# A change to a kernel

A Trainium2 kernel in raw Bass. Each change is traced through the code before it is run; then its result is given, and at the end why.

## The inputs

From the reference program:

~~~python
D_MODEL = 1024
BATCH = 1
SEQ = 512
DEPTH = 1
CHUNK = 64
MEM_LEN = 256
HEAD_DIM = 64
SB_HEADS = 8
SB_WIDTH = SB_HEADS * HEAD_DIM
POOL_WINDOWS = (2, 4, 8, 16)
POOL_GROUPS = 4
POOL_GROUP_DIM = 64
POOL_WIDTH = POOL_GROUPS * POOL_GROUP_DIM
X_HEADS = 4
X_WIDTH = X_HEADS * HEAD_DIM
N_BRANCH = 3
IN_COLS = 3 * SB_WIDTH + POOL_WIDTH + X_WIDTH + N_BRANCH * D_MODEL
Q_BLOCK = 128
N_GROUPS = 4
EXPERTS_PER_GROUP = 4
N_EXPERTS = N_GROUPS * EXPERTS_PER_GROUP
TOP_K = 2
EXPERT_FF = 512
EPS = 1e-6
kernel_name = "stickbreak_pool_memxattn_hiermoe_trunk"
_drawn_inputs = setup_inputs
def setup_inputs(seed: int = 0) -> dict:
    key = jax.random.key(seed)
    ks = jax.random.split(key, 24)
    f = jnp.float32
    L, D = DEPTH, D_MODEL
    def nrm(k, shape, fan_in):
        return jax.random.normal(k, shape, f) * (fan_in ** -0.5)
    def gain(k, shape):
        return 1.0 + 0.02 * jax.random.normal(k, shape, f)
    return {
        "x": jax.random.normal(ks[0], (BATCH, SEQ, D), f),
        "mem": jax.random.normal(ks[1], (BATCH, MEM_LEN, D), f),
        "norm_mix": gain(ks[2], (L, D)),
        "norm_mem": gain(ks[3], (L, D)),
        "w_in": nrm(ks[4], (L, D, IN_COLS), D),
        "w_pool": nrm(ks[5], (L, POOL_GROUPS, POOL_GROUP_DIM, POOL_GROUP_DIM), POOL_GROUP_DIM),
        "pool_scale": gain(ks[6], (L, POOL_WIDTH)),
        "w_kv_mem": nrm(ks[7], (L, D, 2 * X_WIDTH), D),
        "w_up_sb": nrm(ks[8], (L, SB_WIDTH, D), SB_WIDTH),
        "w_up_pool": nrm(ks[9], (L, POOL_WIDTH, D), POOL_WIDTH),
        "w_up_x": nrm(ks[10], (L, X_WIDTH, D), X_WIDTH),
        "w_out": nrm(ks[11], (L, D, D), D),
        "norm_ffn": gain(ks[12], (L, D)),
        "w_group": nrm(ks[13], (L, D, N_GROUPS), D),
        "b_group": 0.01 * jax.random.normal(ks[14], (L, N_GROUPS), f),
        "w_router": nrm(ks[15], (L, D, N_EXPERTS), D),
        "b_router": 0.01 * jax.random.normal(ks[16], (L, N_EXPERTS), f),
        "w_gate": nrm(ks[17], (L, N_EXPERTS, D, EXPERT_FF), D),
        "w_up": nrm(ks[18], (L, N_EXPERTS, D, EXPERT_FF), D),
        "w_down": nrm(ks[19], (L, N_EXPERTS, EXPERT_FF, D), EXPERT_FF),
        "norm_final": gain(ks[20], (D,)),
    }
def setup_inputs(seed=0):
    import zlib
    import numpy as np
    out = dict(_drawn_inputs(seed))
    spreads = {}
    factors = {'norm_mix': 2.848,
     'norm_mem': 8.0,
     'pool_scale': 11.289,
     'b_group': 35.248,
     'b_router': 52.688,
     'norm_final': 8.689,
     'norm_ffn': 8.0}
    for name, (base, spread) in spreads.items():
        noise = np.random.default_rng([zlib.crc32(name.encode()), seed]).standard_normal(out[name].shape)
        drawn = base * np.exp(spread * noise) if base else spread * noise
        out[name] = __import__('jax').numpy.asarray(drawn.astype(out[name].dtype))
    for name, factor in factors.items():
        out[name] = (out[name] * factor).astype(out[name].dtype)
    return out
~~~

## The kernel

This version passes the check below. Parts that the changes do not touch are left out, as marked.

~~~python
from contextlib import ExitStack
import concourse.bass as bass
from concourse import mybir
F32 = mybir.dt.float32
F32R = mybir.dt.float32r
BF16 = mybir.dt.bfloat16
I32 = mybir.dt.int32
U32 = mybir.dt.uint32
ALU = mybir.AluOpType
ACT = mybir.ActivationFunctionType
AX_X = mybir.AxisListType.X
P = 128
# ... lines 13 to 15 left out
D = 1024
S = 512
MEM = 256
# ... lines 19 to 24 left out
NG, EPG, NE, FF = 4, 4, 16, 512
KD = D // P
TB = S // P
MB = MEM // P
COL_K, COL_V, COL_U, COL_QX, COL_G = 512, 1024, 1536, 1792, 2048
SCALE = DH ** -0.5
OVER = (2 * S - 1) // P
TILES = NE + OVER
SLOT_TILES = TILES + 1
NO_ROW = 4 * S
CW = 2048
SPLIT = 3
RAW = 3
RAW_MOE = 12
RAW_OVER = 6
# ... lines 40 to 46 left out
C_OUT = C_MERGE + PER_DP * (KD // 2)
C_MOE = C_OUT + 4
PER_E = 6
C_OVER = C_MOE + PER_E * NE
DIRECT = 4
assert PER_DP % SPLIT == 0 and PER_E % SPLIT == 0 and RAW_MOE == 2 * PER_E and NE % 2 == 0
ZOFF = {0: 0, 1: 512, 3: 896, 2: 1024}
ZN = {sb: S - P * sb for sb in range(TB)}
ZW = 1280
# ... lines 56 to 62 stand in the diff
    at["end"] = o
    return at
def build_trunk(nc, x, mem, norm_mix, norm_mem, w_in, w_pool, pool_scale, w_kv_mem, w_up_sb,
# ... lines 66 to 71 left out
    def sb(name, shape, dt, region, offset=None):
        size = 1
        for n in shape[1:]:
            size *= n
        size *= 2 if dt == BF16 else 4
        if offset is None:
            offset = cursor.get(region, 0)
            cursor[region] = offset + (size + 31) // 32 * 32
        return nc.alloc_sbuf_tensor_at(name, shape, dt, offset=at[region] + offset)
    KB = 1024
# ... lines 82 to 97 left out
    rstd = sb("rstd", [P, 16], F32, "const")
# ... lines 99 to 101 left out
    nmx = sb("nmx", [P, 2, 8], F32, "const")
    den = sb("den", [P, 2, 8], F32, "const")
# ... lines 104 to 110 stand in the diff
    tile_i = sb("tile_i", [P, 2 * TB], I32, "const")
    tab = sb("tab", [P, 8], I32, "const")
    before = sb("before", [P, NE, NE], F32, "const")
    base_c = sb("base_c", [P, NE], F32, "const")
    slot_no = sb("slot_no", [P, P], I32, "const")
# ... lines 116 to 120 left out
    tile_no = sb("tile_no", [P, SLOT_TILES], I32, "const")
    id_block = sb("id_block", [P, 2 * TB], F32, "const")
    id_row = sb("id_row", [P, 2 * TB], F32, "const")
    y_row = sb("y_row", [P, SLOT_TILES], I32, "const")
# ... lines 125 to 130 stand in the diff
    assert cursor["const"] <= at["ring_hi"] - at["const"], cursor
    ring_hi = sb("ring_hi", [P, SPLIT, CW], F32R, "ring_hi", 0)
    ring_lo = sb("ring_lo", [P, SPLIT, CW], F32R, "ring_lo", 0)
    raw_a = sb("raw_a", [P, RAW, CW], F32, "raw", 0)
    hT_hi = sb("hT_hi", [P, KD, S], F32R, "m", 0)
# ... lines 136 to 180 left out
    x2 = sb("x2", [P, TB, D], F32, "m", 0)
# ... lines 182 to 200 left out
    xe = [sb("xe0", [P, D], F32, "m", 56 * KB), sb("xe1", [P, D], F32, "t", 24 * KB)]
    xT_f = sb("xT_f", [P, D], F32, "m", 32 * KB)
    xT_hi = sb("xT_hi", [P, D], F32R, "m", 32 * KB)
    xT_lo = sb("xT_lo", [P, D], F32R, "m", 36 * KB)
    silu_g = sb("silu_g", [P, FF], F32, "m", 40 * KB)
    act_e = sb("act_e", [P, FF], F32, "m", 42 * KB)
# ... lines 207 to 213 stand in the diff
    def bank(b, n=1):
        return ps[:, 512 * b:512 * (b + n)]
    GATE_BANK = ((6, 2), (0, 1), (4, 5))
# ... lines 217 to 223 stand in the diff
        def sem(name):
            sems[name] = ctx.enter_context(nc.semaphore(name))
            return sems[name]
# ... lines 227 to 233 left out
        raw_full = [sem(f"raw_full{s}") for s in range(RAW_MOE)]
        hi_ready = sem("hi_ready")
        lo_ready = sem("lo_ready")
# ... lines 237 to 295 left out
        x2_ready = sem("x2_ready")
# ... lines 297 to 316 left out
        h2_out = sem("h2_out")
        pool_free = sem("pool_free")
# ... lines 319 to 324 stand in the diff
        xe_l = sem("xe_l")
        silu_ready = sem("silu_ready")
        act_ready = sem("act_ready")
        at_ps = sem("at_ps")
        at_h = sem("at_h")
        at_l = sem("at_l")
        y_a = sem("y_a")
# ... lines 332 to 339 stand in the diff
        def raw_slot(c):
            c0 = c[0]
            if c0 < C_MOE:
                return raw_a[:, c0 % RAW, :], raw_full[c0 % RAW]
            s = (c0 - C_MOE) % RAW_MOE if c0 < C_OVER else (c0 - C_OVER) % RAW_OVER
            return raw_moe[s], raw_full[s]
        def raw_count(c):
            c0, i, per = c
# ... lines 348 to 357 left out
        def split_count(c, less=0):
            n = upto(c, less)
            return n - DIRECT if c[0] >= C_MOE + DIRECT else n
        def upto(c, less=0):
            c0, i, per = c
            n = c0 + 1 - less
            return n if i is None else n + i * per
        def split_hi(act, c, width=CW):
            buf, full = raw_slot(c)
            act.wait_ge(full, raw_count(c))
            if C_MOE + DIRECT <= c[0] < C_MOE + DIRECT + SPLIT and c[1] is None:
                act.wait_ge(chunk_used, C_MOE)
            elif c[0] >= SPLIT or c[1] is not None:
                act.wait_ge(chunk_used, upto(c, SPLIT))
            act.activation(ring_hi[:, c[0] % SPLIT, 0:width], buf[:, 0:width], ACT.Copy).then_inc(hi_ready, 1)
        def split_lo(dve, c, width=CW):
            buf, _ = raw_slot(c)
            s = c[0] % SPLIT
            dve.wait_ge(hi_ready, split_count(c))
            dve.tensor_tensor(ring_lo[:, s, 0:width], buf[:, 0:width],
                              ring_hi[:, s, 0:width].bitcast(F32), ALU.subtract).then_inc(lo_ready, 1)
        def K(c0, i=None, per=0):
            return (c0, i, per)
# ... lines 381 to 386 left out
        def three(pe, out_ap, l_hi, l_lo, r_hi, r_lo, start, stop):
            pe.matmul(out_ap, l_hi, r_hi, start=start, stop=False, skip_group_check=True)
            pe.matmul(out_ap, l_hi, r_lo, start=False, stop=False, skip_group_check=True)
            return pe.matmul(out_ap, l_lo, r_hi, start=False, stop=stop, skip_group_check=True)
        @block.sync
        def _(sp):
# ... lines 393 to 413 left out
            sp.wait_ge(lo_ready, C_VM - RAW + 1)
            load(K(C_VM), [((0, CW, KD), rows(wkv, 0, KD, XW, 2 * XW))])
            def load_pair(pr):
                sp.wait_ge(lo_ready, C_PAIR[pr] - RAW + 1)
                load(K(C_PAIR[pr]), [((0, 1024, KD), rows(win, 0, KD, pr * P, pr * P + P)),
                                     ((1024, 2048, KD), rows(win, 0, KD, COL_K + pr * P, COL_K + pr * P + P))])
            def load_v(half):
                sp.wait_ge(lo_ready, C_V[half] - RAW + 1)
                c0 = COL_V + 256 * half
# ... lines 423 to 429 left out
            with sp.Fori(0, KD // 2) as dp:
                branch_col = sp.snap(dp * 256)
                for g in range(3):
                    c = K(C_MERGE + g, dp, PER_DP)
                    sp.wait_ge(lo_ready, upto(c, RAW))
                    col = COL_G + g * D
                    load(c, [((0, CW, KD), win[:, bass.ds(dp * 256 + col, 256)].rearrange("(k p) n -> p k n", p=P))])
                for j, (w, kk) in enumerate(((w_up_sb, 4), (w_up_pool, 2), (w_up_x, 2))):
                    c = K(C_MERGE + 3 + j, dp, PER_DP)
                    sp.wait_ge(lo_ready, upto(c, RAW))
                    sp.sem_inc(sp_free, 1)
                    load(c, [((0, kk * 256, kk), w[0][:, bass.ds(branch_col, 256)].rearrange("(k p) n -> p k n", p=P))])
            for i in range(4):
                half, kh = divmod(i, 2)
                sp.wait_ge(lo_ready, C_OUT + i - RAW + 1)
                load(K(C_OUT + i), [((0, CW, 4), rows(w_out[0], 4 * kh, 4 * kh + 4, half * 512, half * 512 + 512))])
            def expert_in(c, i, e):
                k0 = 2 * i * P
                load(c, [((0, CW // 2, 2), w_gate[0, e, k0:k0 + 2 * P, :].rearrange("(k p) n -> p k n", p=P)),
                         ((CW // 2, CW, 2), w_up[0, e, k0:k0 + 2 * P, :].rearrange("(k p) n -> p k n", p=P))])
            def expert_out(c, i, e):
                k0 = 2 * i * P
                load(c, [((0, CW, 2), w_down[0, e, k0:k0 + 2 * P, :].rearrange("(k p) n -> p k n", p=P))])
            def in_flight(c):
                c = K(c[0] - IN_FLIGHT, c[1], c[2])
                sp.sem_inc(sp_free, 1)
                sp.wait_ge(raw_slot(c)[1], raw_count(c))
                sp.sem_inc(sp_free, 1)
            for i in range(4):
                if i < RAW:
                    last = max(c for c in range(C_MOE) if c % RAW == i)
                    sp.wait_ge(lo_ready, last + 1)
# ... lines 462 to 471 left out
            def raw_free(c):
                if c[1] is None and c[0] - RAW_MOE < C_MOE + DIRECT:
                    after(sp, K(c[0] - RAW_MOE))
                else:
                    sp.wait_ge(lo_ready, split_count(c, RAW_MOE))
# ... lines 477 to 490 left out
            with sp.Fori(0, NE // 2 - 2) as j:
                for n in range(2):
# ... lines 493 to 498 left out
                    for i in range(2):
# ... lines 500 to 502 left out
                        expert_out(c, i, e + 3)
            for i in range(2):
                c = K(C_OVER - 2 + i)
# ... lines 506 to 523 stand in the diff
            sp.wait_ge(out_done, 16 * TB)
        @block.gpsimd
        def _(pool):
# ... lines 527 to 558 left out
            step(pool.iota(tile_no[:, :], pattern=[[1, SLOT_TILES]], base=0, channel_multiplier=0))
            step(pool.iota(id_block[:, :], pattern=[[0, 2], [2 * P, TB]], base=-NO_ROW, channel_multiplier=0,
                           allow_small_or_imprecise_dtypes=True))
# ... lines 562 to 568 stand in the diff
            pool.dma_start(wr[:, :, 0:NG], w_group[0].rearrange("(k p) n -> p k n", p=P)).then_inc(small_in, 16)
            pool.dma_start(wr[:, :, NG:NG + NE], w_router[0].rearrange("(k p) n -> p k n", p=P)).then_inc(small_in, 16)
            pool.dma_start(bias_bc[:, 0:NG], b_group[0:1, :].broadcast_to([P, NG])).then_inc(small_in, 16)
            pool.dma_start(bias_bc[:, NG:NG + NE], b_router[0:1, :].broadcast_to([P, NE])).then_inc(small_in, 16)
            pool.wait_ge(av_ps, HEADS)
            pool.dma_start(gffn_bc[:, :], norm_ffn[0:1, :].broadcast_to([P, D])).then_inc(gffn_in, 16)
            after(pool, K(C_OUT - 1))
            pool.dma_start(x2[:, :, :], x[0].rearrange("(t p) d -> p t d", p=P)).then_inc(xres_in, 16)
# ... lines 577 to 582 stand in the diff
            pool.wait_ge(xe_clear, 2)
            pool.wait_ge(h2_out, 16 * TB)
            pool.wait_ge(rows_ready, 1)
            def x_load(tile, b, n):
                if n is not None:
                    pool.wait_ge(xe_ps, 2 * n)
                    pool.sem_inc(pool_free, 1)
                pool.tensor_copy(x_col[b][:, :], x_row[:, bass.ds(tile, 1)]).then_inc(x_col_set, 1)
                pool.wait_ge(x_col_set, tile)
                pool.sem_inc(pool_free, 1)
# ... lines 593 to 636 stand in the diff
                act.wait_ge(ss_ready, n)
                act.activation(std[:, cols], ss[:, cols], ACT.Sqrt, scale=1.0 / D, bias=eps_c[:, :]) \
# ... lines 639 to 649 left out
            act.activation(ring_hi[:, 0, 0:1024], raw_a[:, 0, 0:1024], ACT.Copy).then_inc(qx_half, 1)
            act.wait_ge(raw_full[0], FULL)
            act.activation(ring_hi[:, 0, 1024:CW], raw_a[:, 0, 1024:CW], ACT.Copy).then_inc(hi_ready, 1)
            act.wait_ge(gains_ready, 1)
            for k in range(KD):
                act.wait_ge(hT_ps, k + 1)
                act.activation(hT_hi[:, k, :], bank(k), ACT.Copy,
                               scale=gains[:, k:k + 1]).then_inc(hT_h, 1)
# ... lines 658 to 664 left out
            def proj_hi(c0, dst, src):
                after(act, K(c0))
                act.activation(dst, src, ACT.Copy).then_inc(proj_h, 1)
            proj_hi(C_QX, qx_hi[:, :, :], bank(0, 2))
            for b in range(4):
                act.wait_ge(memT_ps, b + 1)
                for k in (2 * b, 2 * b + 1):
                    act.activation(memT_hi[:, k, :], bank(4 + b)[:, (k % 2) * MEM:(k % 2 + 1) * MEM], ACT.Copy,
                                   scale=gains[:, KD + k:KD + k + 1]).then_inc(memT_h, 1)
            split_hi(act, K(C_KM))
            act.activation(negtri[:, :], tri_f[:, :], ACT.Copy).then_inc(consts_r, 1)
            act.activation(negones[:, :], ones_b[:, :], ACT.Copy, scale=-1.0).then_inc(consts_r, 1)
            act.activation(identb[:, :], ident[:, :], ACT.Copy).then_inc(consts_r, 1)
# ... lines 678 to 681 left out
            def qk_hi(n, b):
# ... lines 683 to 687 left out
                act.activation(dst, bank(b), ACT.Copy, scale=1.0 if n % 2 else SCALE).then_inc(qk_h, 1)
            def v_hi_part(i, b):
# ... lines 690 to 693 left out
                act.activation(v_hi[:, 2 * (i % 2):2 * (i % 2) + 2, 256 * (i // 2):256 * (i // 2) + 256],
                               bank(b).rearrange("p (t n) -> p t n", t=2), ACT.Copy).then_inc(v_h, 1)
# ... lines 696 to 701 left out
            def cross_t(r):
# ... lines 703 to 705 left out
                act.activation(pT_hi[:, :, :], bank(4, 4), ACT.Copy).then_inc(xt_h, 1)
# ... lines 707 to 718 left out
            for c in range(2):
                act.activation(plT_hi[:, c, :], bank(c), ACT.Copy,
                               scale=gains[:, 2 * KD + c:2 * KD + c + 1]).then_inc(pool_h, 1)
# ... lines 722 to 734 left out
            def logarithm(n):
# ... lines 736 to 740 left out
                act.activation(log_in[:, :], log_in[:, :], ACT.Exp, scale=-1.0).then_inc(act_c, 1)
                act.wait_ge(act_c, 2 * n + 2)
                act.activation(log_in[:, :], log_in[:, :], ACT.Ln, bias=1.0).then_inc(z_ln, 1)
            def soften(n):
                act.wait_ge(z_soft, n + 1)
                act.activation(soft_hi[:, :], soft[:, :], ACT.Copy).then_inc(soft_h, 1)
# ... lines 747 to 752 left out
            for n in range(HEADS + 1):
# ... lines 754 to 768 left out
                if n >= 1:
# ... lines 770 to 772 left out
                    act.activation(sbT_hi[rows, m // 2, :], bank(7)[rows, :], ACT.Copy).then_inc(av_h, 1)
# ... lines 774 to 778 left out
            with act.Fori(0, KD // 2) as dp:
# ... lines 780 to 789 left out
                act.activation(mgT_hi[:, bass.ds(dp * 2, 2), :], merged[:, :, :], ACT.Copy).then_inc(mg_h, 1)
# ... lines 791 to 793 left out
            def square(t):
                act.wait_ge(x2_ready, t + 1)
                act.wait_ge(ss_ready, MB + TB + t)
                act.activation(h2[:, t, :], x2[:, t, :], ACT.Square, accum_out=ss[:, 8 + t:9 + t]).then_inc(ss_ready, 1)
                root(slice(8 + t, 9 + t), MB + TB + t + 1)
            def x2T_evacuate(t):
                act.wait_ge(x2T_ps, t + 1)
                act.activation(x2T[:, t, 0:4, :], bank(2 - 2 * (t % 2)), ACT.Copy)
                act.activation(x2T[:, t, 4:8, :], bank(3 - 2 * (t % 2)), ACT.Copy).then_inc(x2T_a, 1)
# ... lines 803 to 809 left out
            act.activation(h2[:, last, 0:512], x2[:, last, 0:512], ACT.Square, accum_out=ss[:, 6:7]).then_inc(sq_a, 1)
            act.wait_ge(x2T_ps, TB)
            act.activation(x2T[:, last, 0:4, :], bank(0), ACT.Copy).then_inc(x2T_a, 1)
            act.wait_ge(x2_ready, TB)
            act.wait_ge(ss_ready, MB + TB + last)
# ... lines 815 to 817 left out
            act.wait_ge(ss_ready, MB + 2 * TB)
            act.activation(std[:, 11:12], ss[:, 11:12], ACT.Sqrt, scale=1.0 / D, bias=ms[:, 6:7]).then_inc(std_ready, 1)
# ... lines 820 to 824 left out
            def xe_hi(n):
                for u in range(2):
                    act.wait_ge(xe_ps, 2 * n - 1 + u)
                    act.activation(xT_hi[:, 512 * u:512 * u + 512], bank(2 + u), ACT.Copy).then_inc(xe_h, 1)
            def silu(c):
                after(act, c)
                act.activation(silu_g[:, :], bank(0), ACT.Silu).then_inc(silu_ready, 1)
            def aT_h(n):
                act.wait_ge(at_ps, n)
                act.activation(aT_hi[:, :], bank(4), ACT.Copy).then_inc(at_h, 1)
# ... lines 835 to 841 stand in the diff
                                     scale=gains[:, 2 * KD + 2 + k:2 * KD + 3 + k])
            ins.then_inc(xe_h, 2)
            silu(K(C_MOE + 3))
            xe_hi(2)
            for i in range(PER_E):
                split_hi(act, K(C_MOE + 4 + i + 2))
                if i == 1:
                    aT_h(1)
# ... lines 850 to 856 stand in the diff
                        split_hi(act, K(C_MOE + 10 + PER_E * n + i + 2, j, RAW_MOE))
                        if i == 0:
                            y_half(K(C_MOE + 9 + PER_E * n, j, RAW_MOE), n, step + 1)
                        if i == 1:
                            aT_h(step + 2)
# ... lines 862 to 884 stand in the diff
        @block.tensor
        def _(pe):
            def chunk(c):
                pe.wait_ge(lo_ready, split_count(c))
# ... lines 889 to 909 left out
            for c in range(2):
                for k in range(KD):
                    if c == 0:
                        pe.wait_ge(hT_l, k + 1)
                        if k == 4:
                            pe.wait_ge(lo_ready, 1)
# ... lines 916 to 919 left out
            pe.wait_ge(xn_ready, TB + MB)
# ... lines 921 to 1222 left out
            def x_transpose(n, b, loads, read):
                pe.wait_ge(xe_in[b], loads * 16)
                if read is not None:
                    pe.wait_ge(xe_l, 2 * read)
                for k in range(KD):
                    ins = pe.transpose(bank(2, 2)[:, k * P:(k + 1) * P], xe[b][:, k * P:(k + 1) * P], ident[:, :])
                    if k % 4 == 3:
                        ins.then_inc(xe_ps, 1)
            def gate_up(n, c0, i, j, before, per=RAW_MOE):
                if i == 2:
                    pe.wait_ge(xe_l, 2 * n)
                if i == 0:
                    pe.wait_ge(xe_l, 2 * n - 1)
                    if before is not None:
                        pe.wait_ge(act_ready, before)
                wh, wl = chunk(K(c0 + i, j, per))
                for kk in range(2):
                    k = 2 * i + kk
                    for u in range(2):
                        o = u * 1024 + kk * 512
                        ins = three(pe, bank(u), xT_hi[:, k * P:(k + 1) * P], xT_lo[:, k * P:(k + 1) * P],
                                    wh[:, o:o + 512], wl[:, o:o + 512], k == 0, k == KD - 1)
                ins.then_inc(chunk_used, 1)
            def a_transpose(n, read):
                pe.wait_ge(act_ready, n)
                if read is not None:
                    pe.wait_ge(at_l, read)
# ... lines 1250 to 1256 stand in the diff
                    pe.wait_ge(y_v, read)
                for i in range(2):
                    wh, wl = chunk(K(c0 + i, j, per))
                    for kk in range(2):
                        f = 2 * i + kk
                        for half in range(2):
                            o = kk * 1024 + half * 512
# ... lines 1264 to 1269 stand in the diff
                if i == 0:
                    pe.wait_ge(xe_h, 2)
# ... lines 1272 to 1281 left out
            x_transpose(2, 1, 1, 1)
            for i in range(4):
                gate_up(2, C_MOE + 4, i, None, 1)
                if i == 1:
# ... lines 1286 to 1292 stand in the diff
                        gate_up(step + 3, C_MOE + 10 + PER_E * n, i, j, step + 2)
                        if i == 1:
# ... lines 1295 to 1312 stand in the diff
            def link(ins):
                n_link[0] += 1
                ins.then_inc(dve_c, 1)
                dve.wait_ge(dve_c, n_link[0])
            def rsqrt(cols, n):
                dve.wait_ge(ss_ready, n)
                link(dve.tensor_scalar(ms[:, cols], ss[:, cols], 1.0 / D, EPS, ALU.mult, ALU.add))
                dve.wait_ge(std_ready, n)
                link(dve.reciprocal(rstd[:, cols], std[:, cols]))
                newton(cols)
# ... lines 1323 to 1335 left out
            for t in range(TB):
                rsqrt(slice(t, t + 1), t + 1)
                dve.tensor_scalar(xn[:, t, :], xn[:, t, :], rstd[:, t:t + 1], None, ALU.mult).then_inc(xn_ready, 1)
            dve.wait_ge(qx_half, 17)
            dve.tensor_tensor(ring_lo[:, 0, 0:1024], raw_a[:, 0, 0:1024], ring_hi[:, 0, 0:1024].bitcast(F32),
                              ALU.subtract).then_inc(qx_lo_a, 1)
            def hT_low(k):
                dve.wait_ge(hT_h, k + 1)
                dve.scalar_tensor_tensor(hT_lo[:, k, :], bank(k), gains[:, k:k + 1],
                                         hT_hi[:, k, :].bitcast(F32), ALU.mult, ALU.subtract).then_inc(hT_l, 1)
# ... lines 1346 to 1349 left out
            dve.tensor_tensor(ring_lo[:, 0, 1024:CW], raw_a[:, 0, 1024:CW], ring_hi[:, 0, 1024:CW].bitcast(F32),
                              ALU.subtract).then_inc(lo_ready, 1)
# ... lines 1352 to 1364 left out
            for b in range(4):
                dve.wait_ge(memT_h, 2 * b + 2)
                for k in (2 * b, 2 * b + 1):
                    dve.scalar_tensor_tensor(memT_lo[:, k, :], bank(4 + b)[:, (k % 2) * MEM:(k % 2 + 1) * MEM],
                                             gains[:, KD + k:KD + k + 1], memT_hi[:, k, :].bitcast(F32),
                                             ALU.mult, ALU.subtract).then_inc(memT_l, 1)
# ... lines 1371 to 1407 left out
            dve.tensor_tensor(pool_a[:, :, U0:], pool_a[:, :, U0:], pool_u[:, :, U0:], ALU.subtract).then_inc(pool_d, 1)
            def qk_lo(n, b):
                dve.wait_ge(qk_h, n + 1)
                hi, lo = (k_hi, k_lo) if n % 2 else (q_hi, q_lo)
# ... lines 1412 to 1628 left out
            dve.tensor_scalar(ms[:, 6:7], ss[:, 6:7], 1.0 / D, EPS, ALU.mult, ALU.add).then_inc(ms_a, 1)
# ... lines 1630 to 1634 left out
            dve.wait_ge(ss_ready, MB + 2 * TB)
# ... lines 1636 to 1638 left out
            dve.wait_ge(std_ready, MB + 2 * TB)
# ... lines 1640 to 1644 left out
            dve.tensor_tensor(ex[:, :, 4:5], v2[:, :].unsqueeze(2), v1[:, :].unsqueeze(2), ALU.subtract).then_inc(r_max, 1)
            place_last()
            def xe_lo(n):
                for u in range(2):
                    part = slice(512 * u, 512 * u + 512)
                    dve.wait_ge(xe_h, 2 * n - 1 + u)
                    dve.tensor_tensor(xT_lo[:, part], bank(2 + u), xT_hi[:, part].bitcast(F32), ALU.subtract).then_inc(xe_l, 1)
# ... lines 1652 to 1695 left out
            dve.tensor_copy(tab[:, :], rt[13][:, 0, 0:8]).then_inc(route_ready, 1)
# ... lines 1697 to 1700 left out
            split_lo(dve, K(C_MOE + DIRECT))
            split_lo(dve, K(C_MOE + DIRECT + 1))
            dve.wait_ge(r_exp, 1)
            link(dve.tensor_reduce(sm[0][:, :], ex[:, :, 0:NG], AX_X, ALU.add))
# ... lines 1705 to 1712 stand in the diff
            def aT_l(n):
                dve.wait_ge(at_h, n)
                dve.tensor_tensor(aT_lo[:, :], bank(4), aT_hi[:, :].bitcast(F32), ALU.subtract).then_inc(at_l, 1)
# ... lines 1716 to 1722 stand in the diff
                split_lo(dve, K(C_MOE + 4 + i + 2))
                if i == 1:
                    aT_l(1)
# ... lines 1726 to 1732 stand in the diff
                        split_lo(dve, K(C_MOE + 10 + PER_E * n + i + 2, j, RAW_MOE))
                        if i == 0:
                            y_half(K(C_MOE + 9 + PER_E * n, j, RAW_MOE), n, step + 1)
                        if i == 1:
                            aT_l(step + 2)
# ... lines 1738 to 1769 stand in the diff
def kernel(**inputs):
    import numpy as np
# ... lines 1772 to 1783 left out
~~~

## The check

Each version is built for the chip and then run in the instruction-level simulator with its race detector on. The run must end, and the outputs must be finite and agree with the reference within bounds. A version can fail by a data race, a semaphore race, a deadlock, NaN or inf, wrong values, a read of memory that it has not written, or a refusal by the build. The simulator fills memory that was never written with NaN and refuses most reads of bytes that still belong to an earlier tile.

## Change 1, to the kernel above

~~~diff
--- before.py
+++ after.py
@@ -56,7 +56,7 @@
 def stage_map(base):
     at = {}
     o = base
-    for name, size in (("const", 9984), ("ring_hi", 4 * CW * SPLIT), ("ring_lo", 4 * CW * SPLIT),
+    for name, size in (("const", 10048), ("ring_hi", 4 * CW * SPLIT), ("ring_lo", 4 * CW * SPLIT),
                        ("raw", 4 * CW * RAW), ("m", 98304), ("t", 30720)):
         at[name] = o
         o += size
@@ -104,7 +104,7 @@
     rden = sb("rden", [P, 2, 8], F32, "const")
     jm = sb("jm", [P, NE], F32, "const")
     e128 = sb("e128", [P, NE], F32, "const")
-    wts = sb("wts", [P, 2, TB], F32, "const")
+    wts = sb("wts", [P, TB, 2], F32, "const")
     slot_f = sb("slot_f", [P, 2 * TB], F32, "const")
     slot_i = sb("slot_i", [P, 2 * TB], I32, "const")
     part_i = sb("part_i", [P, 2 * TB], I32, "const")
@@ -125,6 +125,8 @@
     x_row = sb("x_row", [P, SLOT_TILES], I32, "const")
     x_col = [sb(f"x_col{b}", [P, 1], I32, "const") for b in range(2)]
     y_col = [sb(f"y_col{b}", [P, 1], I32, "const") for b in range(2)]
+    t_col = [sb(f"t_col{b}", [P, 1], I32, "const") for b in range(2)]
+    w_col = [sb(f"w_col{b}", [P, 1], F32, "const") for b in range(2)]
     lgs = sb("lgs", [P, TB, NG + NE], F32, "const")
     ex = sb("ex", [P, TB, 8], F32, "const")
     sm = [sb(f"sm{i}", [P, TB], F32, "const") for i in range(8)]
@@ -207,7 +209,6 @@
     aT_hi = sb("aT_hi", [P, FF], F32R, "m", 44 * KB)
     aT_lo = sb("aT_lo", [P, FF], F32R, "m", 46 * KB)
     ye = [sb("ye0", [P, D], F32, "m", 48 * KB), sb("ye1", [P, D], F32, "m", 52 * KB)]
-    y_in = sb("y_in", [P, TB, 2, D], F32, "m", 16 * KB)
     gfin_bc = sb("gfin_bc", [P, D], F32, "m", 60 * KB)
     junk3 = sb("junk3", [P, D], F32, "m", 52 * KB)
     ps = nc.alloc_psum_tensor("ps", [P, 8 * 512], F32)
@@ -217,7 +218,8 @@
     def gate_pair(g):
         return bank(GATE_BANK[g][0], 2).rearrange("p (c t) -> p c t", c=2)
     h2_rows = nc.dram_tensor("h2_rows", [S, D], F32, kind="Internal").ap()
-    y_rows = nc.dram_tensor("y_rows", [2 * S, D], F32, kind="Internal").ap()
+    acc_rows = nc.dram_tensor("acc_rows", [S, D], F32, kind="Internal").ap()
+    w_rows = nc.dram_tensor("w_rows", [2 * S, 1], F32, kind="Internal").ap()
     ctx = ExitStack()
     with ctx:
         sems = {}
@@ -319,6 +321,13 @@
         xe_clear = sem("xe_clear")
         x_col_set = sem("x_col_set")
         y_col_set = sem("y_col_set")
+        t_col_set = sem("t_col_set")
+        w_clear = sem("w_clear")
+        wts_ready = sem("wts_ready")
+        w_rows_out = sem("w_rows_out")
+        w_in_col = [sem("w_in_col0"), sem("w_in_col1")]
+        acc_in = sem("acc_in")
+        acc_done = sem("acc_done")
         xe_in = [sem("xe_in0"), sem("xe_in1")]
         xe_ps = sem("xe_ps")
         xe_h = sem("xe_h")
@@ -332,8 +341,7 @@
         y_v = sem("y_v")
         y_out = [sem("y_out0"), sem("y_out1")]
         ye_free = sem("ye_free")
-        y_back = [sem(f"y_back{t}") for t in range(TB)]
-        comb_ready = sem("comb_ready")
+        acc_back = [sem(f"acc_back{t}") for t in range(TB)]
         res_ready = sem("res_ready")
         out_done = sem("out_done")
         block = ctx.enter_context(nc.Block())
@@ -506,18 +514,23 @@
                 raw_free(c)
                 expert_out(c, i, NE - 1)
             n_over = sp.value_load(tab[0:1, 0:1], min_val=0, max_val=OVER)
-            with sp.Fori(0, OVER) as j:
-                with sp.If(n_over > j):
-                    e = sp.value_load(tab[0:1, bass.ds(j + 1, 1)], min_val=0, max_val=NE - 1)
-                    for i in range(4):
-                        c = K(C_OVER + i, j, PER_E)
-                        sp.wait_ge(lo_ready, split_count(c, RAW_OVER))
-                        expert_in(c, i, e)
-                    for i in range(2):
-                        c = K(C_OVER + 4 + i, j, PER_E)
-                        sp.wait_ge(lo_ready, split_count(c, RAW_OVER))
-                        expert_out(c, i, e)
-                sp.nop()
+            with sp.If(n_over > 0):
+                with sp.Fori(0, OVER) as j:
+                    with sp.If(n_over > j):
+                        e = sp.value_load(tab[0:1, bass.ds(j + 1, 1)], min_val=0, max_val=NE - 1)
+                        for i in range(4):
+                            c = K(C_OVER + i, j, PER_E)
+                            sp.wait_ge(lo_ready, split_count(c, RAW_OVER))
+                            expert_in(c, i, e)
+                        for i in range(2):
+                            c = K(C_OVER + 4 + i, j, PER_E)
+                            sp.wait_ge(lo_ready, split_count(c, RAW_OVER))
+                            expert_out(c, i, e)
+                    sp.nop()
+            sp.nop()
+            sp.wait_ge(acc_done, 1)
+            for t in range(TB):
+                sp.dma_start(x2[:, t, :], acc_rows[t * P:(t + 1) * P, :]).then_inc(acc_back[t], 16)
             for t in range(TB):
                 sp.wait_ge(res_ready, t + 1)
                 sp.dma_start(out[0, t * P:(t + 1) * P, :], x2[:, t, :]).then_inc(out_done, 16)
@@ -562,7 +575,6 @@
             step(pool.iota(id_row[:, :], pattern=[[1, 2], [0, TB]], base=0, channel_multiplier=2,
                            allow_small_or_imprecise_dtypes=True))
             pool.sem_inc(consts_ready, 1)
-            pool.sem_inc(ye_free, 2)
             for g in range(4):
                 lo = DH * (g % 2)
                 pool.dma_start(wp[lo:lo + DH, g // 2, lo:lo + DH], w_pool[0, g]).then_inc(small_in, 16)
@@ -577,6 +589,9 @@
             for t in range(TB):
                 pool.wait_ge(h2_ready, t + 1)
                 pool.dma_start(h2_rows[t * P:(t + 1) * P, :], h2[:, t, :]).then_inc(h2_out, 16)
+                if t < TB - 1:
+                    pool.wait_ge(x2_ready, t + 1)
+                    pool.dma_start(acc_rows[t * P:(t + 1) * P, :], x2[:, t, :]).then_inc(acc_in, 16)
             after(pool, K(C_OUT + 3))
             for b in range(2):
                 pool.memset(xe[b][:, :], 0.0).then_inc(xe_clear, 1)
@@ -593,44 +608,72 @@
                 pool.indirect_dma_start(xe[b][:, :], None, h2_rows[:, :],
                                         bass.IndirectOffsetOnAxis(x_col[b][:, :].bitcast(U32), 0),
                                         bounds_check=S - 1, oob_is_err=False).then_inc(xe_in[b], 16)
-            def y_store(tile, b, before):
+            def w_load(tile, b):
+                pool.tensor_copy(y_col[b][:, :], y_row[:, bass.ds(tile, 1)]).then_inc(y_col_set, 1)
+                pool.wait_ge(y_col_set, tile + 1)
+                pool.sem_inc(pool_free, 1)
+                pool.indirect_dma_start(w_col[b][:, :], None, w_rows[:, :],
+                                        bass.IndirectOffsetOnAxis(y_col[b][:, :].bitcast(U32), 0),
+                                        bounds_check=2 * S - 1, oob_is_err=False).then_inc(w_in_col[b], 16)
+            def t_load(tile, b):
+                pool.tensor_copy(t_col[b][:, :], x_row[:, bass.ds(tile, 1)]).then_inc(t_col_set, 1)
+                pool.wait_ge(t_col_set, tile + 1)
+                pool.sem_inc(pool_free, 1)
+            def y_store(tile, b, earlier, following):
+                t_load(tile, b)
+                if earlier is not None:
+                    pool.wait_ge(y_out[1 - b], 16 * earlier)
+                    pool.sem_inc(pool_free, 1)
+                    pool.wait_ge(w_in_col[1 - b], 16 * (earlier + 1))
+                    pool.sem_inc(ye_free, 1)
                 pool.wait_ge(y_a, tile + 1)
                 pool.wait_ge(y_v, tile + 1)
                 pool.sem_inc(pool_free, 1)
-                pool.tensor_copy(y_col[b][:, :], y_row[:, bass.ds(tile, 1)]).then_inc(y_col_set, 1)
-                pool.wait_ge(y_col_set, tile + 1)
-                pool.sem_inc(pool_free, 1)
-                pool.indirect_dma_start(y_rows[:, :], bass.IndirectOffsetOnAxis(y_col[b][:, :].bitcast(U32), 0),
-                                        ye[b][:, :], None, bounds_check=2 * S - 1, oob_is_err=False).then_inc(y_out[b], 16)
-                if before is not None:
-                    pool.wait_ge(y_out[1 - b], 16 * before)
-                    pool.sem_inc(ye_free, 1)
+                pool.indirect_dma_start(acc_rows[:, :], bass.IndirectOffsetOnAxis(t_col[b][:, :].bitcast(U32), 0),
+                                        ye[b][:, :], None, bounds_check=S - 1, oob_is_err=False,
+                                        compute_op=ALU.add).then_inc(y_out[b], 16)
+                if following is not None:
+                    w_load(following, b)
             x_load(1, 1, None)
             x_load(2, 0, None)
+            pool.dma_start(acc_rows[(TB - 1) * P:TB * P, :], x2[:, TB - 1, :]).then_inc(acc_in, 16)
             pool.dma_start(gfin_bc[:, :], norm_final.rearrange("(a d) -> a d", a=1).broadcast_to([P, D])).then_inc(gfin_in, 16)
+            for b in range(2):
+                pool.memset(w_col[b][:, :], 0.0).then_inc(w_clear, 1)
             x_load(3, 1, 2)
-            y_store(0, 0, None)
+            pool.wait_ge(wts_ready, 1)
+            pool.dma_start(w_rows.rearrange("(t p r) o -> p t (r o)", p=P, r=2), wts[:, :, :]).then_inc(w_rows_out, 16)
+            pool.wait_ge(w_clear, 2)
+            pool.wait_ge(w_rows_out, 16)
+            w_load(0, 0)
+            w_load(1, 1)
+            pool.wait_ge(w_in_col[0], 16)
+            pool.sem_inc(ye_free, 1)
+            pool.wait_ge(w_in_col[1], 16)
+            pool.sem_inc(ye_free, 1)
+            pool.wait_ge(acc_in, 16 * TB)
+            y_store(0, 0, None, 2)
             with pool.Fori(0, NE // 2 - 2) as j:
                 for n in range(2):
                     step = pool.snap(j * 2 + n)
                     x_load(step + 4, n, step + 3)
-                    y_store(step + 1, (n + 1) % 2, j + 1)
-            x_load(NE, 0, NE - 1)
+                    y_store(step + 1, (n + 1) % 2, j + 1, step + 3)
             for tile in range(NE - 3, NE):
-                y_store(tile, tile % 2, (tile + 1) // 2)
+                y_store(tile, tile % 2, (tile + 1) // 2, tile + 2 if tile + 2 <= NE else None)
             pool.wait_ge(route_ready, 1)
             n_over = pool.value_load(tab[0:1, 0:1], min_val=0, max_val=OVER)
-            with pool.Fori(0, OVER) as j:
-                with pool.If(n_over > j):
-                    x_load(j + NE + 1, 0, j + NE + 1)
-                    y_store(j + NE, 0, None)
-                    pool.wait_ge(y_out[0], (j + NE // 2 + 1) * 16)
-                    pool.sem_inc(ye_free, 1)
-                pool.nop()
             pool.wait_ge(y_out[1], NE // 2 * 16)
-            for t in range(TB):
-                pool.dma_start(y_in[:, t, :, :], y_rows[2 * t * P:2 * (t + 1) * P, :].rearrange("(p r) d -> p r d", r=2)) \
-                    .then_inc(y_back[t], 16)
+            with pool.If(n_over > 0):
+                with pool.Fori(0, OVER) as j:
+                    with pool.If(n_over > j):
+                        x_load(j + NE, 0, j + NE)
+                        y_store(j + NE, 0, None, j + NE + 1)
+                        pool.wait_ge(y_out[0], (j + NE // 2 + 1) * 16)
+                        pool.sem_inc(pool_free, 1)
+                        pool.wait_ge(w_in_col[0], (j + NE // 2 + 2) * 16)
+                        pool.sem_inc(ye_free, 1)
+                    pool.nop()
+            pool.sem_inc(acc_done, 1)
         @block.scalar
         def _(act):
             def root(cols, n):
@@ -835,7 +878,7 @@
             def y_half(c, b, free):
                 after(act, c)
                 act.wait_ge(ye_free, free)
-                act.activation(ye[b][:, 0:512], bank(5), ACT.Copy).then_inc(y_a, 1)
+                act.activation(ye[b][:, 0:512], bank(5), ACT.Copy, scale=w_col[b][:, :]).then_inc(y_a, 1)
             act.wait_ge(xe_ps, 1)
             for k in range(4):
                 ins = act.activation(xT_f[:, k * P:(k + 1) * P], bank(2)[:, k * P:(k + 1) * P], ACT.Copy,
@@ -850,7 +893,7 @@
                 if i == 3:
                     silu(K(C_MOE + 7))
                     xe_hi(3)
-            with act.Fori(0, NE // 2 - 1) as j:
+            with act.Fori(0, NE // 2 - 2) as j:
                 for n in range(2):
                     step = act.snap(j * 2 + n)
                     for i in range(PER_E):
@@ -862,23 +905,38 @@
                         if i == 3:
                             silu(K(C_MOE + 13 + PER_E * n, j, RAW_MOE))
                             xe_hi(step + 4)
+            for step in (NE - 4, NE - 3):
+                c0 = C_MOE + 10 + PER_E * step
+                for i in range(PER_E):
+                    if step == NE - 3 and i == PER_E - 1:
+                        aT_h(NE)
+                    split_hi(act, K(c0 + i + 2))
+                    if i == 0:
+                        y_half(K(c0 - 1), step % 2, step + 1)
+                    if i == 1:
+                        aT_h(step + 2)
+                    if i == 3:
+                        silu(K(c0 + 3))
+                        if step == NE - 4:
+                            xe_hi(NE)
             y_half(K(C_OVER - 3), 0, NE - 1)
-            aT_h(NE)
             y_half(K(C_OVER - 1), 1, NE)
             act.wait_ge(route_ready, 1)
             n_over = act.value_load(tab[0:1, 0:1], min_val=0, max_val=OVER)
-            with act.Fori(0, OVER) as j:
-                with act.If(n_over > j):
-                    for i in range(PER_E):
-                        split_hi(act, K(C_OVER + i, j, PER_E))
-                    silu(K(C_OVER + 3, j, PER_E))
-                    xe_hi(j + NE + 2)
-                    aT_h(j + NE + 1)
-                    y_half(K(C_OVER + 5, j, PER_E), 0, j + NE + 1)
-                act.nop()
+            with act.If(n_over > 0):
+                with act.Fori(0, OVER) as j:
+                    with act.If(n_over > j):
+                        xe_hi(j + NE + 1)
+                        for i in range(PER_E):
+                            split_hi(act, K(C_OVER + i, j, PER_E))
+                        silu(K(C_OVER + 3, j, PER_E))
+                        aT_h(j + NE + 1)
+                        y_half(K(C_OVER + 5, j, PER_E), 0, j + NE + 1)
+                    act.nop()
+            act.nop()
             act.preload_act_table_set("sqrt_and_others")
             for t in range(TB):
-                act.wait_ge(comb_ready, t + 1)
+                act.wait_ge(acc_back[t], 16)
                 act.wait_ge(ss_ready, MB + 2 * TB + t)
                 act.activation(junk3[:, :], x2[:, t, :], ACT.Square, accum_out=ss[:, 12 + t:13 + t]).then_inc(ss_ready, 1)
                 root(slice(12 + t, 13 + t), MB + 2 * TB + t + 1)
@@ -1250,7 +1308,7 @@
                 for f in range(4):
                     ins = pe.transpose(bank(4)[:, f * P:(f + 1) * P], act_e[:, f * P:(f + 1) * P], ident[:, :])
                 ins.then_inc(at_ps, 1)
-            def down(n, c0, j, read, per=RAW_MOE):
+            def down(n, c0, j, read, per=RAW_MOE, between=None):
                 pe.wait_ge(at_l, n)
                 if read is not None:
                     pe.wait_ge(y_a, read)
@@ -1264,6 +1322,8 @@
                             ins = three(pe, bank(5 + half), aT_hi[:, f * P:(f + 1) * P], aT_lo[:, f * P:(f + 1) * P],
                                         wh[:, o:o + 512], wl[:, o:o + 512], f == 0, f == 3)
                     ins.then_inc(chunk_used, 1)
+                    if i == 0 and between is not None:
+                        between()
             for i in range(4):
                 raw, full = raw_slot(K(C_MOE + i))
                 pe.wait_ge(full, raw_count(K(C_MOE + i)))
@@ -1286,7 +1346,7 @@
                     a_transpose(1, None)
             x_transpose(3, 0, 1, 2)
             down(1, C_MOE + 8, None, None)
-            with pe.Fori(0, NE // 2 - 1) as j:
+            with pe.Fori(0, NE // 2 - 2) as j:
                 for n in range(2):
                     step = pe.snap(j * 2 + n)
                     for i in range(4):
@@ -1295,18 +1355,30 @@
                             a_transpose(step + 2, step + 1)
                     x_transpose(step + 4, (n + 1) % 2, j + 2, step + 3)
                     down(step + 2, C_MOE + 14 + PER_E * n, j, step + 1)
-            a_transpose(NE, NE - 1)
+            for step in (NE - 4, NE - 3):
+                c0 = C_MOE + 10 + PER_E * step
+                for i in range(4):
+                    gate_up(step + 3, c0, i, None, step + 2)
+                    if i == 1:
+                        a_transpose(step + 2, step + 1)
+                if step == NE - 4:
+                    x_transpose(NE, 1, NE // 2, NE - 1)
+                    down(step + 2, c0 + 4, None, step + 1)
+                else:
+                    down(step + 2, c0 + 4, None, step + 1, between=lambda: a_transpose(NE, NE - 1))
             down(NE, C_OVER - 2, None, NE - 1)
             pe.wait_ge(route_ready, 1)
             n_over = pe.value_load(tab[0:1, 0:1], min_val=0, max_val=OVER)
-            with pe.Fori(0, OVER) as j:
-                with pe.If(n_over > j):
-                    for i in range(4):
-                        gate_up(j + NE + 1, C_OVER, i, j, j + NE, PER_E)
-                    x_transpose(j + NE + 2, 0, j + NE // 2 + 1, j + NE + 1)
-                    a_transpose(j + NE + 1, j + NE)
-                    down(j + NE + 1, C_OVER + 4, j, j + NE, PER_E)
-                pe.nop()
+            with pe.If(n_over > 0):
+                with pe.Fori(0, OVER) as j:
+                    with pe.If(n_over > j):
+                        x_transpose(j + NE + 1, 0, j + NE // 2, j + NE)
+                        for i in range(4):
+                            gate_up(j + NE + 1, C_OVER, i, j, j + NE, PER_E)
+                        a_transpose(j + NE + 1, j + NE)
+                        down(j + NE + 1, C_OVER + 4, j, j + NE, PER_E)
+                    pe.nop()
+            pe.nop()
         @block.vector
         def _(dve):
             n_link = [0]
@@ -1705,8 +1777,8 @@
             e2 = ex[:, :, 4:5].rearrange("p t o -> p (t o)")
             link(dve.tensor_scalar(sm[1][:, :], e2, 1.0, None, ALU.add))
             link(dve.tensor_tensor(sm[0][:, :], sm[0][:, :], sm[1][:, :], ALU.mult))
-            link(dve.reciprocal(wts[:, 0, :], sm[0][:, :]))
-            link(dve.tensor_tensor(wts[:, 1, :], wts[:, 0, :], e2, ALU.mult))
+            link(dve.reciprocal(wts[:, :, 0], sm[0][:, :]))
+            dve.tensor_tensor(wts[:, :, 1], wts[:, :, 0], e2, ALU.mult).then_inc(wts_ready, 1)
             def gated(n):
                 dve.wait_ge(silu_ready, n)
                 dve.tensor_tensor(act_e[:, :], bank(1), silu_g[:, :], ALU.mult).then_inc(act_ready, 1)
@@ -1716,7 +1788,7 @@
             def y_half(c, b, free):
                 after(dve, c)
                 dve.wait_ge(ye_free, free)
-                dve.tensor_copy(ye[b][:, 512:1024], bank(6)).then_inc(y_v, 1)
+                dve.tensor_scalar(ye[b][:, 512:1024], bank(6), w_col[b][:, :], None, ALU.mult).then_inc(y_v, 1)
             gated(1)
             xe_lo(2)
             for i in range(PER_E):
@@ -1726,7 +1798,7 @@
                 if i == 3:
                     gated(2)
                     xe_lo(3)
-            with dve.Fori(0, NE // 2 - 1) as j:
+            with dve.Fori(0, NE // 2 - 2) as j:
                 for n in range(2):
                     step = dve.snap(j * 2 + n)
                     for i in range(PER_E):
@@ -1738,32 +1810,40 @@
                         if i == 3:
                             gated(step + 3)
                             xe_lo(step + 4)
+            for step in (NE - 4, NE - 3):
+                c0 = C_MOE + 10 + PER_E * step
+                for i in range(PER_E):
+                    if step == NE - 3 and i == PER_E - 1:
+                        aT_l(NE)
+                    split_lo(dve, K(c0 + i + 2))
+                    if i == 0:
+                        y_half(K(c0 - 1), step % 2, step + 1)
+                    if i == 1:
+                        aT_l(step + 2)
+                    if i == 3:
+                        gated(step + 3)
+                        if step == NE - 4:
+                            xe_lo(NE)
             y_half(K(C_OVER - 3), 0, NE - 1)
-            aT_l(NE)
             y_half(K(C_OVER - 1), 1, NE)
             n_over = dve.value_load(tab[0:1, 0:1], min_val=0, max_val=OVER)
-            with dve.Fori(0, OVER) as j:
-                with dve.If(n_over > j):
-                    for i in range(PER_E):
-                        split_lo(dve, K(C_OVER + i, j, PER_E))
-                    gated(j + NE + 1)
-                    xe_lo(j + NE + 2)
-                    aT_l(j + NE + 1)
-                    y_half(K(C_OVER + 5, j, PER_E), 0, j + NE + 1)
-                dve.nop()
+            with dve.If(n_over > 0):
+                with dve.Fori(0, OVER) as j:
+                    with dve.If(n_over > j):
+                        xe_lo(j + NE + 1)
+                        for i in range(PER_E):
+                            split_lo(dve, K(C_OVER + i, j, PER_E))
+                        gated(j + NE + 1)
+                        aT_l(j + NE + 1)
+                        y_half(K(C_OVER + 5, j, PER_E), 0, j + NE + 1)
+                    dve.nop()
+            dve.nop()
             dve.wait_ge(gfin_in, 16)
-            for t in range(TB + 1):
-                if t < TB:
-                    dve.wait_ge(y_back[t], 16)
-                    link(dve.scalar_tensor_tensor(x2[:, t, :], y_in[:, t, 0, :], wts[:, 0, t:t + 1], x2[:, t, :],
-                                                  ALU.mult, ALU.add))
-                    dve.scalar_tensor_tensor(x2[:, t, :], y_in[:, t, 1, :], wts[:, 1, t:t + 1], x2[:, t, :],
-                                             ALU.mult, ALU.add).then_inc(comb_ready, 1)
-                if t >= 1:
-                    u = t - 1
-                    rsqrt(slice(12 + u, 13 + u), MB + 2 * TB + u + 1)
-                    dve.scalar_tensor_tensor(x2[:, u, :], x2[:, u, :], rstd[:, 12 + u:13 + u], gfin_bc[:, :],
-                                             ALU.mult, ALU.mult).then_inc(res_ready, 1)
+            for t in range(TB):
+                rsqrt(slice(12 + t, 13 + t), MB + 2 * TB + t + 1)
+                dve.wait_ge(acc_back[t], 16)
+                dve.scalar_tensor_tensor(x2[:, t, :], x2[:, t, :], rstd[:, 12 + t:13 + t], gfin_bc[:, :],
+                                         ALU.mult, ALU.mult).then_inc(res_ready, 1)
 _INS = ["x", "mem", "norm_mix", "norm_mem", "w_in", "w_pool", "pool_scale", "w_kv_mem", "w_up_sb", "w_up_pool",
         "w_up_x", "w_out", "norm_ffn", "w_group", "b_group", "w_router", "b_router", "w_gate", "w_up", "w_down",
         "norm_final"]
~~~

### Trace

1. The hunks in order.
- `stage_map`: const 9984 to 10048.
- `wts` becomes [P, TB, 2]; new `t_col`, `w_col`; `y_in` removed.
- DRAM: `y_rows` replaced by `acc_rows` and `w_rows`. New semaphores `t_col_set`, `w_clear`, `wts_ready`, `w_rows_out`, `w_in_col`, `acc_in`, `acc_done`, `acc_back`.
- SP: overflow loop under an outer If; `x2` reloaded from `acc_rows`.
- Pool: the early `ye_free` increment removed; `x2` copied to `acc_rows`; `w_load`, `t_load`, accumulating `y_store`.
- ACT, PE, DVE: main loop 7 to 6 trips, steps 12 and 13 unrolled; `y_half` scales by `w_col`; overflow reordered; `down` gains `between`; tail combine removed.

2. Space. Regions sum to 10048 + 3·24576 + 98304 + 30720 = 212800 bytes above `base`. About 208 KiB is usable, so next to nothing remains; the value of `base` is not printed. The const region needs 4 new [P, 1] columns at 32 bytes, 128 bytes, against 64 added; the earlier slack lies in omitted lines, and nothing printed contradicts it.

3. Is `acc_rows` complete before scatters start? Three rows blocks are copied in the h2 loop after `x2_ready`, the fourth after `h2_ready` reached TB. `pool.wait_ge(acc_in, 16 * TB)` precedes `y_store(0, ...)`, and 4 DMAs make exactly 64. That closes it.

4. Can two accumulating scatters overlap? The Trainium skill's DMA page says an accumulate can lose another write that lands between its read and write, and that the earlier semaphore must be awaited. Tile 1 (j=0, n=0) waits `y_out[0]` ≥ 16, tile 0. Tile 2 waits `y_out[1]` ≥ 16, tile 1. Tile 8 (j=3, n=1) waits `y_out[1]` ≥ 64, tiles 1, 3, 5, 7. Tile 15 waits `y_out[0]` ≥ 128, tiles 0 to 14. Then `y_out[1]` ≥ 128 covers tile 15. In overflow, j=0 waits `y_out[0]` ≥ 144. The chain is serial. Within a tile one token occurs once, since its two experts differ.

5. `w_col` and `ye_free`. Tile 0 needs 1, given after `w_in_col[0]` ≥ 16; tile 1 needs 2, after `w_in_col[1]` ≥ 16. `y_store(1)` waits `y_out[0]` ≥ 16 and `w_in_col[0]` ≥ 32, the loads for 0 and 2, then makes 3. `y_store(15)` waits `w_in_col[0]` ≥ 144 (loads 0, 2, ..., 16) and makes 17, which overflow tile 16 asks. `w_load(following, b)` comes only after `y_a` and `y_v` of the tile that used that column. Counts agree.

6. Who writes `w_col` for empty slots? `pool.memset(w_col[b], 0.0)` with `w_clear` ≥ 2 before `w_load`. `w_rows` is written as row 2·(128t + p) + r from `wts`, ordered by `wts_ready` and `w_rows_out`. `y_col[0]` is rewritten for tile 2 after `w_in_col[0]` ≥ 16. `t_col[b]` is rewritten after the preceding `y_store` waited on that side's scatter. All covered.

7. Transposes of x. PE calls n = 4..15 in six trips and `x_transpose(NE, 1, NE // 2, NE - 1)` at step 12: tile 15 is load 8 on `xe_in[1]`. Overflow asks `x_load(16, 0, 16)`, `xe_ps` ≥ 32, reached by transpose 16; PE then waits `xe_in[0]` ≥ 128, tiles 2..16. ACT's early `xe_hi(17)` overwrites `xT_hi`; its earlier `silu(K(c0 + 3))` already waited for the last gate_up. Closed.

8. Does the unrolled step 13 keep `aT_hi` safe? Here c0 = C_MOE + 88. PE does gate_up(16) on chunks 88..91 (offsets from C_MOE), with `a_transpose(15, 14)` after i=1. Then `down(15, c0 + 4, ..., between=lambda: a_transpose(NE, NE - 1))` uses chunk 92 with f = 0, 1, then runs `between()`, then chunk 93 with f = 2, 3. Those last matmuls read `aT_hi[:, f * P:(f + 1) * P]` and `aT_lo` of tile 14, columns 256..511.

9. What holds the next writer of `aT_hi`? ACT at step 13, i = 5 runs `aT_h(NE)`: `act.wait_ge(at_ps, n)` with n = 16, then a copy of bank 4 into all of `aT_hi[:, :]`. `at_ps` reaches 16 when the transposes inside `between()` end, which precedes chunk 93's matmuls on PE. In the loop form, the transpose of step+2 follows the whole of `down(step + 1)`, so `at_ps` implied that the readers had finished; here it no longer does.

10. Does another ACT wait cover chunk 93? Before that point in step 13: `split_hi(K(c0 + 6))` at i = 4 waits `upto(c, SPLIT)` = C_MOE + 94 + 1 − 3 = C_MOE + 92, chunks through 91. `silu(K(c0 + 3))` waits for chunk 91. `y_half(K(c0 - 1))` concerns chunk 87. The split at i = 5, which would need only chunk 92, comes after `aT_h(NE)`. No printed wait reaches chunk 93's use.

11. DVE likewise: `aT_l(NE)` waits `at_h` ≥ 16 and writes all of `aT_lo`, with `l_lo` still to be read for f = 2, 3. Its `split_lo` calls wait on ACT's `hi_ready`, not on chunk 93. The same hole appears on a second buffer.

12. Could PE's chunk 93 always finish first? Its `chunk(c)` needs `lo_ready` for chunk 93, split at i = 3, already ahead. PE starts those matmuls just after the transposes, with fp32-class products over 512 columns, eight groups... corrected: 2 kk × 2 halves × 3 = 12 matmuls. ACT's copy starts on the same event that frees PE, so the two run together and nothing orders them.

13. Bank 4 itself: `a_transpose(16, 15)` waits `at_l` ≥ 15, so its readers are done, and chunks 92, 93 write banks 5 and 6. No PSUM conflict there. No cyclic wait appears either: `act_ready` 16 comes from `gated(16)` at i = 3, ahead of PE's need for it.

14. Weighing: the accumulation, weight and slot chains close. The overwrite of `aT_hi` (and `aT_lo`) against the second half of `down(15)` occurs on every run, regardless of routing, before any output. The detector is expected to report an unordered write and read in SBUF; wrong values would be only its consequence.

Verdict before the run: it fails with a data race (chance of passing: 4 in 100).

### Result

The version failed with a data race.

~~~text
RaceCondition: Single-core race (core 0)
WRITE(aT_hi_206) without proper synchronization with prior op READ(aT_hi_206) which is PE instruction #3474, but this WRITE is only synchronized with PE instructions through #3469.
Prior Instruction I-4355 :  PE Matmult out=[dt.float32@ps_set+3072:[[4096, 128], [1, 512]]] in=[dt.float32r@ring_lo_112_set+4608:[[6144, 128], [1, 512]], dt.float32r@aT_hi_206_set+256:[[512, 128], [1, 128]]] start_tensor_calc=False stop_tensor_calc=False tile_size=(128, 128) tile_position=(0, 0) 
Current Instruction I-1638 : ACT Activation wait:S[at_ps]>=16 out=[dt.float32r@aT_hi_206_set:[[512, 128], [1, 512]]] in=[dt.float32@ps_set+2048:[[4096, 128], [1, 512]], 0, 1, 0] func=ActivationFunctionType.Copy  update:S[at_h]++1
~~~

## Trying a fix

Steps 8 to 11 found it: the ACT write is `aT_h(NE)`; PE #3474 reads `aT_hi` at column 256, f = 2 in chunk 93; `at_ps` covers only PE through #3469. ACT must await chunk 93, `K(c0 + 5)`; `at_h` then protects `aT_lo`.

~~~diff
--- before.py
+++ after.py
@@ -910,4 +910,5 @@
                 for i in range(PER_E):
                     if step == NE - 3 and i == PER_E - 1:
+                        after(act, K(c0 + 5))
                         aT_h(NE)
                     split_hi(act, K(c0 + i + 2))
~~~

`after` should make ACT wait for the last reader of tile 14, and DVE follows through `at_h`. Chunk 93 needs its split at i = 3, `gated(16)` at i = 3 and `aT_l(15)` at i = 1, all earlier, so no cycle appears. No space or count changes, and the early transposes stay. The body of `after` is left out; an accumulation or tail fault hidden by this race is the main risk. Chance of passing: 85 in 100.

The patched version passed the check.

The pass confirms that a wait for chunk 93 ahead of `aT_h(NE)` orders `aT_hi`, and `aT_lo` through `at_h`; the patched version was not run on a chip. It cures the fault. It gives up overlap: the copy, and the split of `K(c0 + 7)` behind it, wait for chunk 93. "ACT must await chunk 93" holds only while both tiles share one buffer. The forecast took the left-out `after` from its uses.

## Why change 1 failed

Rule: a semaphore covers only what precedes its increment (code and message). In the kernel before the change `a_transpose(NE, NE - 1)` stood after the whole of `down`, and the Trainium skill has matmuls complete in program order, so `at_ps` covered the reads too. Engines run independently by the Trainium skill, so a chip could be harmed as well; not run.

The trace in hindsight. The verdict before the run was right. Steps 8 to 10 decided it: the second half of `down` comes after the increment that releases `aT_h(NE)`, and the other printed ACT waits reach chunk C_MOE + 91. The fault named in step 11, `aT_lo` overwritten by `aT_l(NE)`, has the same cause; the new ACT wait covers it as well, since `aT_l(NE)` waits for the `at_h` increment that follows. Step 2 rested on an unprinted `base` and omitted const lines, and step 3 took the last `x2` block as covered by `h2_ready`, whose increments are left out; the patched version's pass settles both for the simulator. The same pass supports steps 4 to 7, though what they say of the overflow tiles only if the run reached such tiles, which the result does not show.

To carry over. When an instruction that increments a semaphore is moved ahead of others on its engine, check whether any wait on that semaphore also relied on those others having finished, such as the matmuls that still read a buffer about to be rewritten.
